# A change to a kernel

A Trainium2 kernel in Tile. Each change is traced through the code before it is run; then its result is given, and at the end why.

## The inputs

From the reference program:

~~~python
D_MODEL = 1024
BATCH = 1
SEQ = 1024
DEPTH = 1
NSA_HEADS = 8
NSA_KV_GROUPS = 2
NSA_HEAD_DIM = 64
CMP_BLOCK = 32
CMP_STRIDE = 16
CMP_HIDDEN = 128
SEL_BLOCK = 64
SEL_TOPK = 8
WINDOW = 512
Q_BLOCK = 128
GLA_HEADS = 4
GLA_DK = 64
GLA_DV = 128
GLA_CHUNK = 64
GLA_LOWRANK = 16
GLA_TAU = 16.0
D_FF = 2816
EPS = 1e-6
NEG_INF = -1e30
FORCE = 1e9
NSA_Q_W = NSA_HEADS * NSA_HEAD_DIM
NSA_KV_W = NSA_KV_GROUPS * NSA_HEAD_DIM
GLA_K_W = GLA_HEADS * GLA_DK
GLA_V_W = GLA_HEADS * GLA_DV
D_MIX = NSA_Q_W + GLA_V_W
IN_SPLITS = (NSA_Q_W, NSA_KV_W, NSA_KV_W, NSA_KV_W, NSA_KV_W, NSA_KV_W, NSA_KV_W, NSA_HEADS * 3, GLA_K_W, GLA_K_W, GLA_V_W, GLA_V_W, GLA_LOWRANK)
D_IN_PROJ = sum(IN_SPLITS)
kernel_name = 'nsa_gla_macaron_hybrid'
_drawn_inputs = setup_inputs
def setup_inputs(seed: int = 0) -> dict:
    key = jax.random.key(seed)
    ks = jax.random.split(key, 24)
    f32 = jnp.float32
    def nrm(k, shape, scale):
        return jax.random.normal(k, shape, f32) * scale
    def gain(k, n):
        return 1.0 + 0.02 * jax.random.normal(k, (DEPTH, n), f32)
    L = DEPTH
    return {
        'x': nrm(ks[0], (BATCH, SEQ, D_MODEL), 1.0),
        'ffn1_norm': gain(ks[1], D_MODEL),
        'ffn1_w_gate': nrm(ks[2], (L, D_MODEL, D_FF), D_MODEL ** -0.5),
        'ffn1_w_up': nrm(ks[3], (L, D_MODEL, D_FF), D_MODEL ** -0.5),
        'ffn1_w_down': nrm(ks[4], (L, D_FF, D_MODEL), D_FF ** -0.5),
        'mix_norm': gain(ks[5], D_MODEL),
        'w_in': nrm(ks[6], (L, D_MODEL, D_IN_PROJ), D_MODEL ** -0.5),
        'nsa_pe_k': nrm(ks[7], (L, CMP_BLOCK, NSA_HEAD_DIM), 0.02),
        'nsa_w1_k': nrm(ks[8], (L, CMP_BLOCK * NSA_HEAD_DIM, CMP_HIDDEN), (CMP_BLOCK * NSA_HEAD_DIM) ** -0.5),
        'nsa_w2_k': nrm(ks[9], (L, CMP_HIDDEN, NSA_HEAD_DIM), CMP_HIDDEN ** -0.5),
        'nsa_pe_v': nrm(ks[10], (L, CMP_BLOCK, NSA_HEAD_DIM), 0.02),
        'nsa_w1_v': nrm(ks[11], (L, CMP_BLOCK * NSA_HEAD_DIM, CMP_HIDDEN), (CMP_BLOCK * NSA_HEAD_DIM) ** -0.5),
        'nsa_w2_v': nrm(ks[12], (L, CMP_HIDDEN, NSA_HEAD_DIM), CMP_HIDDEN ** -0.5),
        'gla_w_a2': nrm(ks[13], (L, GLA_LOWRANK, GLA_K_W), GLA_LOWRANK ** -0.5),
        'gla_b_a': nrm(ks[14], (L, GLA_K_W), 0.1),
        'gla_norm': gain(ks[15], GLA_DV),
        'w_out': nrm(ks[16], (L, D_MIX, D_MODEL), D_MIX ** -0.5),
        'ffn2_norm': gain(ks[17], D_MODEL),
        'ffn2_w_gate': nrm(ks[18], (L, D_MODEL, D_FF), D_MODEL ** -0.5),
        'ffn2_w_up': nrm(ks[19], (L, D_MODEL, D_FF), D_MODEL ** -0.5),
        'ffn2_w_down': nrm(ks[20], (L, D_FF, D_MODEL), D_FF ** -0.5),
        'final_norm': 1.0 + 0.02 * jax.random.normal(ks[21], (D_MODEL,), f32),
    }
def setup_inputs(seed=0):
    import zlib
    import numpy as np
    out = dict(_drawn_inputs(seed))
    spreads = {}
    factors = {'ffn1_norm': 5.148,
     'mix_norm': 3.223,
     'nsa_pe_k': 200.0,
     'nsa_pe_v': 200.0,
     'gla_b_a': 3.404,
     'gla_norm': 21.069,
     'ffn2_norm': 29.276,
     'final_norm': 20.714}
    for name, (base, spread) in spreads.items():
        noise = np.random.default_rng([zlib.crc32(name.encode()), seed]).standard_normal(out[name].shape)
        drawn = base * np.exp(spread * noise) if base else spread * noise
        out[name] = __import__('jax').numpy.asarray(drawn.astype(out[name].dtype))
    for name, factor in factors.items():
        out[name] = (out[name] * factor).astype(out[name].dtype)
    return out
~~~

## The kernel

This version passes the check below. Parts that the changes do not touch are left out, as marked.

~~~python
from contextlib import ExitStack
import concourse.bass as bass
import concourse.tile as tile
from concourse import mybir
F32 = mybir.dt.float32
R32 = mybir.dt.float32r
BF = mybir.dt.bfloat16
I32 = mybir.dt.int32
AF = mybir.ActivationFunctionType
OP = mybir.AluOpType
AX = mybir.AxisListType
PSUM = bass.MemoryType.PSUM
D = 1024
T = 1024
KT = 8
FT = 22
EPS = 1e-6
NEG = -1e30
class Layer:
    def __init__(self, ctx, tc, ins, out, dbg):
        self.ctx, self.tc, self.nc = ctx, tc, tc.nc
        self.ins, self.out, self.dbg = ins, out, dbg
        nc = self.nc
        pool = lambda name, bufs=1, **kw: ctx.enter_context(tc.tile_pool(name=name, bufs=bufs, **kw))
        self.const = pool("const")
        self.ident = self.const.tile([128, 128], F32, name="ident")
        self.ones = self.const.tile([128, 1], F32, name="ones")
        self.gains = self.const.tile([128, 4, KT], F32, name="gains")
        self.mhalf = self.const.tile([128, 4], F32, name="mhalf")
# ... lines 30 to 32 left out
        self.ps = pool("ps", 1, space=PSUM)
# ... lines 34 to 36 left out
        self.side, self.owed, self.turn = [], 0, False
        ctx.enter_context(tc.manual_schedule())
    def tick(self, n=1):
        for _ in range(n):
            self.settle()
            if self.owed and (self.turn or not self.side):
                self.owed -= 1
                self.fetch()
                self.turn = False
            elif self.side:
                self.turn = True
                try:
                    next(self.side[0])
                except StopIteration:
                    self.side.pop(0)
    def drain(self):
        while self.side:
            self.tick()
    def later(self, n):
        self.owed += n
    def weight(self, i):
        while self.wnext <= i:
            self.owed -= 1
            self.fetch()
        if any(w is self.wtile[i] for w, _ in self.wrest):
            self.settle()
        return self.wtile[i]
    def load_consts(self):
        nc = self.nc
        nc.vector.memset(self.ones, 1.0)
        nc.vector.memset(self.mhalf, -0.5)
        nc.gpsimd.dma_start(self.ident, self.ins["c_ident"])
        nc.gpsimd.dma_start(self.gains, self.ins["gains"])
        self.cg = self.const.tile([128, 256], F32, name="cg")
        nc.gpsimd.dma_start(self.cg, self.ins["c_gla"])
        self.gn = self.const.tile([128, 128], F32, name="gn")
        nc.gpsimd.dma_start(self.gn, self.ins["gla_norm"].to_broadcast([128, 128]))
    def open_inner(self, h=[]):
        self.inner = self.inner or ExitStack()
        pool = lambda name, bufs: self.inner.enter_context(self.tc.tile_pool(name=name, bufs=bufs))
        self.ring = [pool(f"w{i}", 2) for i in range(3)]
        hp = pool("hp", 1)
        return h + [hp.tile([128, 2, KT, 512], R32, name=f"h{i}") for i in range(len(h), 2)]
    def open_half(self):
        self.inner = ExitStack()
        hp = self.inner.enter_context(self.tc.tile_pool(name="h0p", bufs=1))
        return [hp.tile([128, 2, KT, 512], R32, name="h0")]
    def close_inner(self):
        self.inner.close()
        self.inner = None
    def pair(self):
        return self.ps.tile([128, 2, 512], F32, name="pair", tag="s", bufs=2)
    def one_bank(self, i):
        return self.ps.tile([128, 512], F32, name="bank", tag=f"b{i}")
    def bank(self):
        self.nbank += 1
        return self.one_bank(self.nbank % 3)
    def split(self, hi, lo, src):
        self.nc.scalar.activation(hi, src, AF.Copy)
        self.nc.vector.tensor_tensor(lo, src, hi.bitcast(F32), OP.subtract)
    def mm3(self, ps, w, x, first, last):
        mm = self.nc.tensor.matmul
        mm(ps, w[0], x[0], start=first, stop=False, skip_group_check=True)
        mm(ps, w[0], x[1], start=False, stop=False, skip_group_check=True)
        mm(ps, w[1], x[0], start=False, stop=last, skip_group_check=True)
    def weights(self, srcs):
        self.wsrc, self.wraw, self.wtile, self.wrest, self.wnext = list(srcs), {}, {}, [], 0
    def raws(self, i):
        for j in range(i, min(i + 3, len(self.wsrc))):
            if j not in self.wraw:
                self.wraw[j] = self.raw.tile([128, 1024], F32, name="raw", tag="raw")
                self.nc.sync.dma_start(self.wraw[j], self.wsrc[j])
    def fetch(self, n=1):
        for _ in range(n):
            i = self.wnext
            if i >= len(self.wsrc):
                return
            self.raws(i)
            w = self.ring[i % 6 // 2].tile([128, 2, 1024], R32, name="w", tag="w")
            self.settle()
            self.nc.scalar.activation(w[:, 0], self.wraw[i], AF.Copy)
            self.wrest.append((w, self.wraw[i]))
            self.wtile[i] = w
            self.wnext += 1
    def settle(self):
        for w, raw in self.wrest:
            self.nc.vector.tensor_tensor(w[:, 1], raw, w[:, 0].bitcast(F32), OP.subtract)
        self.wrest = []
    def squares(self, st, x, half, k, eng):
        nc = self.nc
        ts = slice(half * 512, half * 512 + 512)
        n = st["n"] = st.get("n", 0) + 1
        sq = self.nt.tile([128, 512], F32, name="acc", bufs=1) if n == 1 else self.nt.tile([128, 512], F32, name="sq")
        nc.scalar.activation(sq, x[:, k, ts], AF.Square)
        st.setdefault("sums", []).append(sq)
        if n > 2:
            acc, prev, _ = st["sums"]
            eng.tensor_tensor(acc, acc, prev, OP.add)
            del st["sums"][1]
    def rms(self, st):
# ... lines 137 to 143 left out
        v = self.small.tile([128, 4], F32, name="v")
        nc.vector.tensor_scalar(v, ss, 1.0 / D, EPS, op0=OP.mult, op1=OP.add)
        r = self.small.tile([128, 4], F32, name="r")
# ... lines 147 to 154 left out
    def norm(self, st, x, h, which, half):
# ... lines 156 to 161 left out
        for k in range(KT + 1):
            if rest:
                rest[0].tensor_tensor(*rest[1:], OP.subtract)
            if k < KT:
                hf = self.nt.tile([128, 512], F32, name="hf")
# ... lines 167 to 171 left out
    def ffn(self, x, h, w, post):
        nc, tc = self.nc, self.tc
        with ExitStack() as ctx:
            tmp = ctx.enter_context(tc.tile_pool(name="tmp", bufs=2))
            ap = ctx.enter_context(tc.tile_pool(name="ap", bufs=2))
            NC = FT // 2
            def gidx(c, j):
                return w + (4 * c if c < 2 else 6 * c - 2) + 2 * j
            def didx(c, j):
                return w + (6 * c + 8 if c < NC - 1 else 6 * NC - 2) + j
            def act(c, j, half, a):
                p = self.pair()
                t = tmp.tile([128, 512], F32, name="t")
# ... lines 185 to 195 left out
                self.split(a[:, 0], a[:, 1], t)
            def down(c, a, half, last=False, last_chunk=False):
                ts = slice(half * 512, half * 512 + 512)
                for ot in range(KT):
# ... lines 200 to 214 left out
            for c in range(NC):
                a = {(j, half): ap.tile([128, 2, 512], R32, name=f"a{j}{half}")
# ... lines 217 to 237 left out
    def fm(self, i, cols, h, half):
        p, w = self.bank(), self.weight(i)
        for k in range(KT):
            ks = slice(k * 128, k * 128 + cols)
            self.mm3(p[:cols], (w[:, 0, ks], w[:, 1, ks]), (h[half][:, 0, k], h[half][:, 1, k]),
                     k == 0, k == KT - 1)
            if k % 2:
                self.tick()
        return p
    def tm(self, p, ws, n, h, i, ks=range(KT), first=True, last=True):
# ... lines 248 to 250 left out
        for k in ks:
# ... lines 252 to 258 left out
            if k % 2:
                self.tick()
    def gates_and_decays(self, gsT, gates, la, wa):
        nc = self.nc
        pg = self.pair()[:, 0].rearrange("p (i c) -> p i c", i=8)
# ... lines 264 to 266 left out
        nc.vector.tensor_scalar(gates, gates, 0.5, 0.5, op0=OP.mult, op1=OP.add)
# ... lines 268 to 280 left out
        nc.scalar.activation(la, la, AF.Exp, scale=-1.0)
        yield
        nc.scalar.activation(la, la, AF.Ln, bias=1.0)
# ... lines 284 to 288 left out
    def gla(self, h, qk, la, gv, wr, og_dram, one, work):
        nc, tc, ins = self.nc, self.tc, self.ins
        triu, amask, gn = self.cg[:, :128], self.cg[:, 128:].bitcast(I32), self.gn
        S = [one.tile([128, 2, 256], F32, name=f"S{i}") for i in range(2)]
        A_sb = [one.tile([128, 4, 128], F32, name=f"A{i}") for i in range(2)]
        qz = [one.tile([128, 2, 2, 128], F32, name=f"qz{i}") for i in range(2)]
        for t in S[:1] + A_sb + qz:
            nc.vector.memset(t, 0.0)
        def decay(i):
            ts = slice(i * 128, i * 128 + 128)
            st = D[i] = {"p": self.pair()}
            b = st["p"][:, 0, :256].rearrange("p (a t) -> p a t", a=2)
            for pr in range(2):
                nc.tensor.matmul(b[:, pr], la[:, i, pr * 128:pr * 128 + 128], triu,
                                 start=(pr == 0), stop=(pr == 1), skip_group_check=True)
            return b
        def decay2(i, b):
            ts = slice(i * 128, i * 128 + 128)
            eb = work.tile([128, 2, 128], F32, name="eb", bufs=3)
            nc.scalar.activation(eb, b, AF.Exp)
            ki = work.tile([128, 2, 128], F32, name="ki")
            nc.scalar.activation(ki, b, AF.Exp, scale=-1.0)
            bl = work.tile([128, 4, 1], F32, name="bl")
            b4 = b.rearrange("p a (c t) -> p (a c) t", c=2)
            nc.vector.tensor_copy(bl, b4[:, :, 63:64])
            es = work.tile([128, 4, 64], F32, name="es")
# ... lines 315 to 320 left out
        def decay3(i):
            ts = slice(i * 128, i * 128 + 128)
            for j in range(2):
                s = slice(j * 64, j * 64 + 64)
                nc.gpsimd.tensor_tensor(qz[i % 2][s, :, j], qk[s, 0:2, ts], D[i]["eb"][s], OP.mult)
        def scores(i, p):
            A = p[:, 1].rearrange("p (h t) -> p h t", h=4)
            for pr in range(2):
                nc.tensor.matmul(A[:, 2 * pr:2 * pr + 2], D[i]["ki"][:, pr], qz[i % 2][:, pr],
                                 start=True, stop=True)
            kp = p[:, 0, 256:].rearrange("p (a t) -> p a t", a=2)
            for pr in range(2):
                nc.tensor.transpose(kp[:, pr], D[i]["kst"][:, pr], self.ident)
            return A, kp
        def scores2(i, A, kp):
            am = A_sb[i % 2]
            nc.vector.copy_predicated(am, amask[:, None, :].to_broadcast([128, 4, 128]), A)
            kt = work.tile([128, 2, 128], F32, name="kt")
            nc.scalar.activation(kt, kp, AF.Copy)
            D[i].update(am=am, kt=kt)
        def update(kt, v):
            kv = self.pair().rearrange("p c (a v) -> p c a v", a=2)
            for c in range(2):
                cs = slice(c * 64, c * 64 + 64)
                for pr in range(2):
                    nc.tensor.matmul(kv[:, c, pr], kt[cs, pr], v[cs, pr * 256:pr * 256 + 256],
                                     start=True, stop=True)
            return kv
        def inter(i, c, o, eb, kv):
            cs = slice(c * 64, c * 64 + 64)
            if i or c:
                for hd in range(4):
                    nc.tensor.matmul(o[cs, hd], qz[i % 2][:, hd // 2, hd % 2, cs],
                                     S[c][:, hd // 2, hd % 2 * 128:hd % 2 * 128 + 128],
                                     start=False, stop=(c == 1 and hd == 3), skip_group_check=True)
            if i < 7 or c == 0:
                for pr in range(2):
                    nc.vector.scalar_tensor_tensor(S[1 - c][:, pr], S[c][:, pr],
                                                   eb[:, pr, c * 64 + 63:c * 64 + 64], kv[:, c, pr],
                                                   op0=OP.mult, op1=OP.add)
        def finish(i, o, sg):
            og = self.nt.tile([128, 512], F32, name="acc", bufs=1).rearrange("p (h t) -> p h t", h=4)
            nc.scalar.activation(og, o, AF.Square)
            ss = work.tile([128, 4], F32, name="ss")
            nc.vector.tensor_reduce(ss, og, AX.X, OP.add)
            nc.vector.tensor_scalar(ss, ss, 4.0 / 128, 4.0 * EPS, op0=OP.mult, op1=OP.add)
            nc.gpsimd.tensor_tensor(ss, ss, self.mhalf, OP.pow)
            og = self.nt.tile([128, 512], F32, name="sq").rearrange("p (h t) -> p h t", h=4)
            for hd in range(4):
                nc.vector.scalar_tensor_tensor(og[:, hd], o[:, hd], ss[:, hd:hd + 1], sg[:, hd],
                                               op0=OP.mult, op1=OP.mult)
            return og
        def out(i, og):
            pT = self.one_bank(3)
            for hd in range(4):
                nc.tensor.transpose(pT[:, hd * 128:hd * 128 + 128], og[:, hd], self.ident)
            ot = work.tile([128, 2, 512], R32, name="ot", bufs=1)
            self.split(ot[:, 0], ot[:, 1], pT)
            half, ts = i // 4, slice(i % 4 * 128, i % 4 * 128 + 128)
            for s in range(2):
                nc.sync.dma_start(og_dram[half][:, s, 4:8, ts],
                                  ot[:, s].bitcast(F32).rearrange("p (h t) -> p h t", h=4))
        def lead():
            for i in range(2):
                b = decay(i)
                decay2(i, b)
                yield
                decay3(i)
                yield
                yield
            p = self.pair()
            sc = scores(0, p)
            scores2(0, *sc)
            yield
# ... lines 395 to 397 left out
        for i in range(8):
# ... lines 399 to 420 left out
            sg = work.tile([128, 4, 128], F32, name="sg", bufs=1)
# ... lines 422 to 434 left out
    def compress(self, X, K1c, K2c, Vc, one):
        nc, tc, ins = self.nc, self.tc, self.ins
        kx = one.tile([128, 64], F32, name="kx")
# ... lines 438 to 442 left out
        W = []
        for b in range(2):
            W.append([one.tile([128, 16, 128], F32, name="w1"), one.tile([128, 64], F32, name="w2"),
                      one.tile([128, 16], F32, name="pe")])
# ... lines 447 to 449 left out
        for b, (w1, w2, pe) in enumerate(W):
# ... lines 451 to 460 left out
            pb = one.tile([128, 1], F32, name="pb")
            nc.vector.tensor_copy(pb, p[:, 128:129])
            z = one.tile([128, 126], F32, name="z")
            nc.vector.tensor_scalar(z, p[:, :126], pb, None, op0=OP.add)
            u = one.tile([128, 126], F32, name="u")
# ... lines 466 to 471 left out
            c = one.tile([64, 128], F32, name="c")
# ... lines 473 to 481 left out
            else:
# ... lines 483 to 486 left out
                for g in range(2):
                    s = slice(g * 64, g * 64 + 63)
                    cg = c[:63, g * 64:g * 64 + 64]
                    hi = one.tile([64, 64], R32, name="hi")
# ... lines 491 to 493 left out
    def queries(self, w, q0, h, Q1d, Q2d, K2, masks, st):
        nc, tc, ins = self.nc, self.tc, self.ins
        cm, idb, cs = masks
        kx = st.tile([128, 1024], F32, name="kx")
        nc.sync.dma_start(kx[64:], ins["c_kx"])
        nc.sync.dma_start(cs, ins["c_sel"])
        def fill():
            for b in range(2):
                for g in range(2):
                    if b == 0:
                        nc.gpsimd.tensor_copy(K2[b, g][64:], kx[64:])
                    else:
                        nc.gpsimd.tensor_copy(K2[b, g][64:96], kx[64:96])
                        nc.gpsimd.memset(K2[b, g][96:].bitcast(F32), 0.0)
            ca = st.tile([128, 1024], F32, name="kx")[:, :768]
            nc.sync.dma_start(ca, ins["c_mask"])
            nc.gpsimd.tensor_copy(cm, ca)
            nc.gpsimd.tensor_copy(idb, self.ident)
        for r in range(4):
            for half in range(2):
                p = self.fm(w + r, 128, h, half) if r else q0[half]
                q = st.tile([128, 2, 512], R32, name="q", bufs=2)
                qf = st.tile([128, 512], F32, name="qf", bufs=2)
                nc.scalar.activation(qf, p, AF.Copy, scale=0.125)
                self.split(q[:, 0], q[:, 1], qf)
                bs = slice(half * 4, half * 4 + 4)
                for g in range(2):
                    for dst, part, s in ((Q1d, 0, 0), (Q1d, 64, 1), (Q2d, 0, 0)):
                        nc.sync.dma_start(dst[bs, part:part + 64, r, g].rearrange("b p t -> p b t"),
                                          q[g * 64:g * 64 + 64, s].bitcast(F32).rearrange("p (b t) -> p b t", b=4))
            self.later(1)
            if r == 0:
                fill()
    def keys(self, w, h, K1, K2, V):
        nc = self.nc
        for b in range(2):
# ... lines 530 to 547 left out
    def attention(self, queries, first, K1, K2, V, K1c, K2c, Vc, gates, og_dram, h0, masks):
        nc, tc, ins = self.nc, self.tc, self.ins
        with ExitStack() as ctx:
            pp = ctx.enter_context(tc.tile_pool(name="pp", bufs=6))
            tp = ctx.enter_context(tc.tile_pool(name="tp", bufs=5))
            one = ctx.enter_context(tc.tile_pool(name="one", bufs=1))
            sp = ctx.enter_context(tc.tile_pool(name="sp", bufs=2))
# ... lines 555 to 560 left out
            selT = one.tile([128, 2, 128], F32, name="selT")
            nc.vector.memset(selT, 0.0)
            cnt = [0, 0]
            def tbank():
                cnt[0] += 1
                return self.one_bank(cnt[0] % 2)
            def cmp(b, Q1, Q2, res):
                s = self.one_bank(3).rearrange("p (h n) -> p h n", h=8)
                nc.tensor.matmul(s, idb, mc[:, b, None, :].to_broadcast([128, 8, 64]), start=True, stop=False,
                                 skip_group_check=True)
                for r in range(4):
                    for g in range(2):
                        i = 2 * r + g
                        nc.tensor.matmul(s[:, i], Q1[:, r, g], K1c[:, g], start=False, stop=False,
                                         skip_group_check=True)
                        nc.tensor.matmul(s[:, i], Q2[:, r, g], K2c[:, g], start=False, stop=(i == 7),
                                         skip_group_check=True)
                    yield
                yield
                nm = sp.tile([128, 8], F32, name="nm")
                nc.vector.tensor_reduce(nm, s, AX.X, OP.max)
                yield
                p = sp.tile([128, 8, 64], F32, name="pc", bufs=1)
                nc.vector.tensor_tensor(p, s, nm[:, :, None].to_broadcast([128, 8, 64]), OP.subtract)
                yield
                yield
                nc.scalar.activation(p, p, AF.Exp)
                yield
                yield
                den = sp.tile([128, 8], F32, name="den")
                nc.vector.tensor_reduce(den, p, AX.X, OP.add)
                yield
                nc.vector.reciprocal(den, den)
                if b == 0:
                    nc.vector.tensor_scalar(den, den, valid, None, op0=OP.mult)
                gc = sp.tile([128, 8], F32, name="gc")
                nc.vector.tensor_copy(gc.rearrange("p (r g) -> p r g", g=2),
                                      gates[:, b, :24].rearrange("p (g r c) -> p r g c", g=2, r=4)[:, :, :, 0])
                wide = lambda t: t[:, :, None].to_broadcast([128, 8, 64])
                if b >= 4:
                    nc.gpsimd.tensor_tensor(p, p, wide(den), OP.mult)
                    pg = sp.tile([128, 8, 64], F32, name="pg", bufs=1)
                    nc.gpsimd.tensor_tensor(pg, p, wide(gc), OP.mult)
                    yield
                    yield from select(b, p, Q2)
                else:
                    nc.vector.tensor_tensor(gc, gc, den, OP.mult)
                    pg = p
                    nc.gpsimd.tensor_tensor(pg, p, wide(gc), OP.mult)
                    for _ in range(4):
                        yield
                pT = self.one_bank(3)
                for r in range(4):
                    nc.tensor.transpose(pT[:, r * 128:r * 128 + 128],
                                        pg[:, 2 * r:2 * r + 2].rearrange("p g n -> p (g n)"), self.ident)
                yield
                pt = tp.tile([128, 2, 512], R32, name="pct", tag="pct", bufs=2)
                nc.scalar.activation(pt[:, 0], pT, AF.Copy)
                yield
                nc.vector.tensor_tensor(pt[:, 1], pT, pt[:, 0].bitcast(F32), OP.subtract)
                res["pc"] = pt
            def select(b, p, Q2):
                yield
                ip = sp.tile([128, 2, 16, 4], F32, name="ip", bufs=1)
                pr = p.rearrange("p (r g) n -> p g n r", g=2)
                nc.vector.tensor_reduce(ip.rearrange("p g s f -> p g (s f)"), pr, AX.X, OP.add)
                yield
                im = sp.tile([128, 2, 16], F32, name="im")
                nc.vector.tensor_reduce(im, ip, AX.X, OP.add)
                nc.vector.tensor_tensor(im[:, :, 1:], im[:, :, 1:], ip[:, :, :15, 3], OP.add)
                nc.vector.tensor_tensor(im, im, keep[:, b - 4, None, :].to_broadcast([128, 2, 16]), OP.mult)
                nc.vector.tensor_tensor(im, im, add[:, b - 4, None, :].to_broadcast([128, 2, 16]), OP.add)
                yield
                sel = selT[:, :, 96:112]
                rk = sp.tile([128, 2, 16], F32, name="rk")
                for g in range(2):
                    vi = im[:, g, None, :].to_broadcast([128, 16, 16])
                    vj = im[:, g, :, None].to_broadcast([128, 16, 16])
                    c1 = sp.tile([128, 16, 16], F32, name="c1", bufs=1)
                    c2 = sp.tile([128, 16, 16], F32, name="c2", bufs=1)
                    nc.vector.tensor_tensor(c1, vi, vj, OP.is_equal)
                    yield
                    nc.vector.tensor_tensor(c2, vi, vj, OP.is_gt)
                    nc.gpsimd.tensor_tensor(c1, c1, tri, OP.mult)
                    nc.gpsimd.tensor_tensor(c1, c1, c2, OP.add)
                    yield
                    yield
                    nc.vector.tensor_reduce(rk[:, g], c1, AX.X, OP.add)
                    yield
                nc.vector.tensor_scalar(sel, rk, 7.5, NEG, op0=OP.is_ge, op1=OP.mult)
                for _ in range(4):
                    yield
                sT = self.one_bank(3)
                for g in range(2):
                    nc.tensor.transpose(sT[:, g * 128:g * 128 + 128], selT[:, g], self.ident)
                yield
                for g in range(2):
                    nc.vector.tensor_copy(Q2[96:, :, g],
                                          sT[96:, None, g * 128:g * 128 + 128].to_broadcast([32, 4, 128]))
                    yield
            def soft(b, br, r, g, Q1, Q2):
                lo = max(0, b - 4) if br else 0
                n = (b + 1 - lo) * 128
                nch = 2 if n > 512 else 1
                w = n // nch
                s = self.pair()
                for c in range(nch):
                    k0 = lo * 128 + c * w
                    for q, kk in ((Q1, K1), (Q2, K2)):
                        nc.tensor.matmul(s[:, c, :w], q[:, r, g], kk[br, g][:, k0:k0 + w], start=(q is Q1),
                                         stop=False, skip_group_check=True)
                masks = [(n - 128, md)]
                if br and b >= 4:
                    masks.append((0, mw))
                for m0, m in masks:
                    c = m0 // w
                    o0 = m0 - c * w
                    nc.tensor.matmul(s[:, c, o0:o0 + 128], idb, m, start=False, stop=True, skip_group_check=True)
                sv = s[:, :nch, :w]
                p = pp.tile([128, 640 if br else 1024], F32, name="p", tag=f"p{br}")
                den = sp.tile([128, 1], F32, name="den1", bufs=4)
                nm = sp.tile([128, 1], F32, name="nm1", bufs=4)
                def top():
                    nc.vector.tensor_reduce(nm, sv, AX.XY, OP.max, negate=True)
                def exp():
                    nc.scalar.activation(p[:, :n].rearrange("p (c w) -> p c w", c=nch), sv, AF.Exp, bias=nm,
                                         accum_out=den)
                def scale():
                    hd = g * 4 + r
                    gt = gates[:, b, hd * 3 + 1 + br:hd * 3 + 2 + br]
                    rd = sp.tile([128, 1], F32, name="rd", bufs=4)
                    nc.vector.reciprocal(rd, den)
                    nc.gpsimd.tensor_scalar(p[:, :n], p[:, :n], rd, gt, op0=OP.mult, op1=OP.mult)
                return dict(p=p, lo=lo, nk=n // 128, top=top, exp=exp, scale=scale)
            mm = nc.tensor.matmul
            late, slot = [], [0]
            def flush(keep=0):
                while len(late) > keep:
                    if keep and late[0][0] and ends and ends[-1][1] == slot[0]:
                        return
                    late.pop(0)[1]()
            def tiles(b, br, g, P, st):
                lo, nk = P[0]["lo"], P[0]["nk"]
                def step(k):
                    cnt[0] += 1
                    t = self.one_bank(cnt[0] % 2)
                    for r in range(4):
                        nc.tensor.transpose(t[:, r * 128:r * 128 + 128], P[r]["p"][:, k * 128:k * 128 + 128],
                                            self.ident)
                    yield
                    pt = tp.tile([128, 2, 512], R32, name="pt", tag="pt")
                    nc.scalar.activation(pt[:, 0], t, AF.Copy)
                    yield
                    nc.vector.tensor_tensor(pt[:, 1], t, pt[:, 0].bitcast(F32), OP.subtract)
                    def product():
                        if br and k == 0:
                            st["o", g] = self.one_bank(2)
                            for i in range(2):
                                mm(st["o", g], Vc[:, g], st["pc"][:, i], start=(i == 0), stop=False,
                                   skip_group_check=True)
                        o, v = st["o", g], V[:, lo + k, 2 * br + g]
                        last = not br and k == nk - 1
                        mm(o, v, pt[:, 0], start=False, stop=False, skip_group_check=True)
                        mm(o, v, pt[:, 1], start=False, stop=last, skip_group_check=True)
                        if last:
                            ends.append((collect(b, g, o), slot[0]))
                            next(ends[-1][0])
                    late.append((br and k == 0, product))
                    yield
                return [step(k) for k in range(nk)]
            def collect(b, g, o):
                f = self.nt.tile([128, 512], F32, name="sq")
                nc.scalar.activation(f, o, AF.Copy)
                yield
                lo = self.nt.tile([128, 512], F32, name="hf")[:64]
                nc.scalar.activation(lo, f[64:], AF.Copy)
                yield
                nc.gpsimd.tensor_tensor(lo, f[:64], lo, OP.add)
                yield
                hi = self.nt.tile([128, 512], F32, name="hf")[:64]
                nc.scalar.activation(hi.bitcast(R32), lo, AF.Copy)
                yield
                nc.gpsimd.tensor_tensor(lo.bitcast(R32), lo, hi, OP.subtract)
                half, ts = b // 4, slice(b % 4 * 128, b % 4 * 128 + 128)
                eng = nc.gpsimd if (b, g) == (7, 1) else nc.sync
                for s, t in enumerate((hi, lo)):
                    eng.dma_start(og_dram[half][g * 64:g * 64 + 64, s, 0:4, ts],
                                  t.rearrange("p (r t) -> p r t", r=4))
            ends = []
            LAG = 3
            Q = {b: first[b] for b in range(2)}
            res = {b: {} for b in range(8)}
            self.side.append(cmp(0, *Q[0], res[0]))
            units = [(b, g, br, r) for b in range(8) for g in range(2) for br in (1, 0) for r in range(4)]
            def step_ends():
                for e in list(ends):
                    if next(e[0], ends) is ends:
                        ends.remove(e)
            def scores(n):
                if n >= len(units):
                    return None
                b, g, br, r = units[n]
                if r == 0 and br and g == 0 and b:
                    self.drain()
                    if b < 7:
                        Q[b + 1] = queries(b + 1)
                return soft(b, br, r, g, *Q[b])
            work, done, prev, P = [], [], None, {}
            nxt = scores(0)
            for n, (b, g, br, r) in enumerate(units):
                cur, slot[0] = nxt, n
                for d in done:
                    d[0] += 1
                if done and done[0][0] > LAG:
                    work += done.pop(0)[1]
                    quota, owed = len(work) / 4, 0.5
                take = []
                if work:
                    owed += quota
                    take = [work.pop(0) for _ in range(min(int(owed), len(work)))]
                    owed -= len(take)
                def side():
                    if b < 7:
                        self.tick()
                cur["top"]()
                if prev:
                    prev["scale"]()
                for t in 2 * take[:2]:
                    next(t)
                cur["exp"]()
                side()
                for t in take[:2]:
# ... lines 793 to 802 left out
                step_ends()
                P.setdefault((b, g, br), []).append(cur)
                if r == 3:
                    done.append([0, tiles(b, br, g, P[b, g, br], res[b])])
                if b < 7:
                    if br and r == 2 and g == 0:
                        self.side.append(cmp(b + 1, *Q[b + 1], res[b + 1]))
                if (b, g, br, r) == (7, 0, 1, 0):
                    self.weights(self.wproj)
                    self.raws(0)
                if (b, g, br, r) == (5, 0, 1, 0):
                    for s in range(2):
                        for k in range(0, KT, 4):
                            nc.gpsimd.dma_start(h0[:, s, k:k + 4], og_dram[0][:, s, k:k + 4])
            prev["scale"]()
            for _, d in done:
                work += d
            for t in work:
                for _ in t:
                    pass
                flush(2)
                step_ends()
            flush()
        return step_ends, ends
    def mixer(self, x, h, w, free_x, new_x):
        nc, tc, ins = self.nc, self.tc, self.ins
        xs = self.xs
        Q1d = self.dram.tile([8, 128, 4, 2, 128], F32, name="Q1d")
        Q2d = self.dram.tile([8, 64, 4, 2, 128], F32, name="Q2d")
        og = [self.dram.tile([128, 2, KT, 512], F32, name=f"og{i}") for i in range(2)]
        gates, K1c, K2c, Vc = self.gates, self.K1c, self.K2c, self.Vc
        with ExitStack() as c2:
            gp = c2.enter_context(tc.tile_pool(name="gp", bufs=1))
            la = gp.tile([128, 8, 256], F32, name="la")
            qk = gp.tile([128, 4, T], F32, name="qk")
            with ExitStack() as c1:
                one = c1.enter_context(tc.tile_pool(name="one", bufs=1))
                gsT = one.tile([64, T], F32, name="gsT")
                unit = one.tile([64, 1], F32, name="unit")
                nc.gpsimd.dma_start(unit, ins["c_unit"])
                X = [one.tile([128, 2, 512], F32, name=f"X{b}") for b in range(2)]
                def ev(i, half, p):
                    ts = slice(half * 512, half * 512 + 512)
                    if i == 0:
                        nc.scalar.activation(gsT[:, ts], p[:64], AF.Identity, bias=unit)
                    elif i > 2:
                        nc.scalar.activation(qk[:, i - 3, ts], p, AF.Copy, scale=0.125 if i < 5 else 1.0)
                    else:
                        p2 = p.rearrange("p (t e) -> p t e", e=2)
                        for g in range(2):
                            for e in range(2):
                                f = nc.vector.tensor_copy if e else nc.scalar.copy
                                f(X[i - 1][e * 64:e * 64 + 64, g, half * 256:half * 256 + 256],
                                  p2[g * 64:g * 64 + 64, :, e])
                for half in range(2):
                    if half:
                        self.drain()
                    for i in range(3 if half else 5):
                        ev(i, half, self.fm(w + i, 64 if i == 0 else 128, h, half))
                        if half:
                            self.later(1)
                free_x()
                cp = c1.enter_context(tc.tile_pool(name="cp", bufs=2))
                wa = cp.tile([32, 256], F32, name="wa", bufs=1)
                nc.gpsimd.dma_start(wa, ins["w_a2"])
                comp = self.compress(X, K1c, K2c, Vc, cp)
                next(comp)
                self.side += [self.gates_and_decays(gsT, gates, la, wa), comp]
                for i, half in ((3, 1), (4, 1), (5, 0), (5, 1), (6, 0), (6, 1)):
                    ev(i, half, self.fm(w + i, 128, h, half))
# ... lines 873 to 875 left out
            gq = c2.enter_context(tc.tile_pool(name="gq", bufs=1))
            work = c2.enter_context(tc.tile_pool(name="work", bufs=2))
            gv = gq.tile([128, 8, 512], F32, name="gv")
            gla = self.gla(h, qk, la, gv, w + 11, og, gq, work)
            next(gla)
            for i in range(8):
# ... lines 882 to 888 left out
            for half in range(2):
                self.nbank = 2 * half + 1
                q0.append(self.fm(w + 15, 128, h, half))
            for _ in gla:
                pass
        with ExitStack() as c3:
            kp = c3.enter_context(tc.tile_pool(name="kp", bufs=1, side="right"))
            K1 = {(b, g): kp.tile([128, T], R32, name=f"K1{b}{g}") for b in range(2) for g in range(2)}
            K2 = {(b, g): kp.tile([128, T], R32, name=f"K2{b}{g}") for b in range(2) for g in range(2)}
            vp = c3.enter_context(tc.tile_pool(name="vp", bufs=1, side="right"))
            V = vp.tile([128, 8, 4, 128], R32, name="V")
            cm = vp.tile([128, 768], BF, name="cm")
            idb = vp.tile([128, 128], BF, name="idb")
            cs = vp.tile([128, 4 * 32 + 256 + 1], F32, name="cs")
            masks = cm, idb, cs
            with tc.tile_pool(name="st", bufs=1, side="right") as st:
                self.queries(w + 15, q0, h, Q1d, Q2d, K2, masks, st)
            qp = c3.enter_context(tc.tile_pool(name="qp", bufs=2, side="right"))
            def queries(b):
                Q1 = qp.tile([128, 4, 2, 128], R32, name="Q1")
                Q2 = qp.tile([128, 4, 2, 128], R32, name="Q2")
                nc.gpsimd.dma_start(Q1, Q1d[b])
                nc.gpsimd.dma_start(Q2[:64], Q2d[b])
                nc.gpsimd.dma_start(Q2[64:], ins["c_qx"][b])
                return Q1, Q2
# ... lines 914 to 936 left out
    def dump(self, name, t):
        if name in self.dbg:
            self.nc.sync.dma_start(self.dbg[name], t)
    def run(self, ffn=True):
        nc, tc, ins = self.nc, self.tc, self.ins
        st = [None]
        def new_x():
            st[0] = ExitStack()
            p = st[0].enter_context(tc.tile_pool(name="xp", bufs=1, side="right"))
            return p.tile([128, KT, T], F32, name="x")
        def free_x():
            st[0].close()
        def order(w):
            r = [w[f, m] for f in range(4) for m in range(2)]
            for c in range(FT // 2 - 1):
                r += [w[2 * c + j, 2] for j in range(2)]
                if c + 2 < FT // 2:
                    r += [w[2 * c + 4 + j, m] for j in range(2) for m in range(2)]
            return r + [w[FT - 2, 2], w[FT - 1, 2]]
        self.gates = self.const.tile([128, 8, 32], F32, name="gates")
        self.K1c = self.const.tile([128, 2, 64], R32, name="K1c")
        self.K2c = self.const.tile([128, 2, 64], R32, name="K2c")
        self.Vc = self.const.tile([128, 2, 128], R32, name="Vc")
# ... lines 960 to 973 left out
        def first(half):
            for k in range(KT):
                self.squares(ns[half], x, half, k, nc.vector)
                yield
            self.fetch(2)
            yield from self.norm(ns[half], x, h, 0, half)
# ... lines 980 to 984 left out
        self.xs = self.dram.tile([128, KT, T], F32, name="xs")
        def post(half, ot):
            self.squares(ns2[half], x, half, ot, nc.gpsimd if half else nc.vector)
            if ot % 4 == 3:
                ts, ks = slice(half * 512, half * 512 + 512), slice(ot - 3, ot + 1)
                nc.sync.dma_start(self.xs[:, ks, ts], x[:, ks, ts])
            if ot == KT - 1:
                self.drain()
                self.side.append(self.norm(ns2[half], x, h, 1, half))
# ... lines 994 to 1009 left out
        def finish(half):
            ts = slice(half * 512, half * 512 + 512)
            yield from self.rms(ns4[half])
            for k in range(KT):
                nc.vector.scalar_tensor_tensor(x[:, k, ts], x[:, k, ts], self.gains[:, 3, k:k + 1],
                                               ns4[half]["rb"], op0=OP.mult, op1=OP.mult)
                nc.sync.dma_start(self.out[:, k, ts], x[:, k, ts])
                if k % 2:
                    yield
        def post2(half, ot):
            self.squares(ns4[half], x, half, ot, nc.vector)
            if ot == KT - 1:
                self.side.append(finish(half))
# ... lines 1023 to 1026 left out
def build(tc, ins, out, dbg=None, **kw):
    with ExitStack() as ctx:
        Layer(ctx, tc, ins, out, dbg or {}).run(**kw)
# ... lines 1030 to 1042 left out
    at = dict(q=0, kc=512, vc=640, ks=768, vs=896, kw=1024, vw=1152, gn=1280, gq=1304, gk=1560, gv=1816,
              gr=2328, ga=2840)
# ... lines 1045 to 1049 left out
    tiles = [feat(np.concatenate([col("ga", 0, 16), zero(16), col("gn", 0, 24), zero(72)], 1))]
# ... lines 1051 to 1077 left out
    same = (i[:, None] <= i[None]) & (i[:, None] // 64 == i[None] // 64)
# ... lines 1079 to 1111 left out
def kernel(**inputs):
# ... lines 1113 to 1117 left out
    for name, a in pack(inputs).items():
        arrays[f"in_{name}_dram"] = a
        ins[name] = nc.dram_tensor(f"in_{name}_dram", a.shape, mybir.dt.from_np(a.dtype),
                                   kind="ExternalInput").ap()
    out = nc.dram_tensor("out_0_dram", (128, KT, T), F32, kind="ExternalOutput").ap()
# ... lines 1123 to 1128 left out
~~~

## The check

Each version is built for the chip and then run in the instruction-level simulator with its race detector on. The run must end, and the outputs must be finite and agree with the reference within bounds. A version can fail by a data race, a semaphore race, a deadlock, NaN or inf, wrong values, a read of memory that it has not written, or a refusal by the build. The simulator fills memory that was never written with NaN and refuses most reads of bytes that still belong to an earlier tile. Tile gives a tile its slot at its first write; tiles of one tag take their slots in the order in which the code first writes them, while other ready work may be reordered; a deadlock over slots is found when the kernel is built.

## Change 1, to the kernel above

~~~diff
--- before.py
+++ after.py
@@ -658,40 +658,51 @@
                     nc.vector.tensor_copy(Q2[96:, :, g],
                                           sT[96:, None, g * 128:g * 128 + 128].to_broadcast([32, 4, 128]))
                     yield
-            def soft(b, br, r, g, Q1, Q2):
+            def soft(b, br, rs, g, Q1, Q2):
                 lo = max(0, b - 4) if br else 0
                 n = (b + 1 - lo) * 128
+                nr = len(rs)
                 nch = 2 if n > 512 else 1
                 w = n // nch
                 s = self.pair()
-                for c in range(nch):
-                    k0 = lo * 128 + c * w
-                    for q, kk in ((Q1, K1), (Q2, K2)):
-                        nc.tensor.matmul(s[:, c, :w], q[:, r, g], kk[br, g][:, k0:k0 + w], start=(q is Q1),
-                                         stop=False, skip_group_check=True)
-                masks = [(n - 128, md)]
-                if br and b >= 4:
-                    masks.append((0, mw))
-                for m0, m in masks:
-                    c = m0 // w
-                    o0 = m0 - c * w
-                    nc.tensor.matmul(s[:, c, o0:o0 + 128], idb, m, start=False, stop=True, skip_group_check=True)
-                sv = s[:, :nch, :w]
-                p = pp.tile([128, 640 if br else 1024], F32, name="p", tag=f"p{br}")
-                den = sp.tile([128, 1], F32, name="den1", bufs=4)
-                nm = sp.tile([128, 1], F32, name="nm1", bufs=4)
+                for i, r in enumerate(rs):
+                    for c in range(nch):
+                        k0 = lo * 128 + c * w
+                        for q, kk in ((Q1, K1), (Q2, K2)):
+                            nc.tensor.matmul(s[:, i + c, :w], q[:, r, g], kk[br, g][:, k0:k0 + w], start=(q is Q1),
+                                             stop=False, skip_group_check=True)
+                    masks = [(n - 128, md)]
+                    if br and b >= 4:
+                        masks.append((0, mw))
+                    for m0, m in masks:
+                        c = i + m0 // w
+                        o0 = m0 % w
+                        nc.tensor.matmul(s[:, c, o0:o0 + 128], idb, m, start=False, stop=True, skip_group_check=True)
+                sv = s[:, :nr * nch, :w]
+                if nr * n > 640 or (nr == 1 and not br):
+                    p = pp.tile([128, 1024], F32, name="p", tag="p0")
+                else:
+                    p = pp.tile([128, 640], F32, name="p", tag="p1")
+                p = p[:, :nr * n].rearrange("p (r n) -> p r n", r=nr)
+                den = sp.tile([128, 2], F32, name="den1", bufs=4)
+                nm = sp.tile([128, 2], F32, name="nm1", bufs=4)
                 def top():
-                    nc.vector.tensor_reduce(nm, sv, AX.XY, OP.max, negate=True)
+                    if nr == 1:
+                        nc.vector.tensor_reduce(nm[:, :1], sv, AX.XY, OP.max, negate=True)
+                    else:
+                        nc.vector.tensor_reduce(nm, sv, AX.X, OP.max, negate=True)
                 def exp():
-                    nc.scalar.activation(p[:, :n].rearrange("p (c w) -> p c w", c=nch), sv, AF.Exp, bias=nm,
-                                         accum_out=den)
+                    for i in range(nr):
+                        nc.scalar.activation(p[:, i].rearrange("p (c w) -> p c w", c=nch), sv[:, i * nch:i * nch + nch],
+                                             AF.Exp, bias=nm[:, i:i + 1], accum_out=den[:, i:i + 1])
                 def scale():
-                    hd = g * 4 + r
-                    gt = gates[:, b, hd * 3 + 1 + br:hd * 3 + 2 + br]
-                    rd = sp.tile([128, 1], F32, name="rd", bufs=4)
-                    nc.vector.reciprocal(rd, den)
-                    nc.gpsimd.tensor_scalar(p[:, :n], p[:, :n], rd, gt, op0=OP.mult, op1=OP.mult)
-                return dict(p=p, lo=lo, nk=n // 128, top=top, exp=exp, scale=scale)
+                    rd = sp.tile([128, 2], F32, name="rd", bufs=4)
+                    nc.vector.reciprocal(rd[:, :nr], den[:, :nr])
+                    for i, r in enumerate(rs):
+                        hd = g * 4 + r
+                        gt = gates[:, b, hd * 3 + 1 + br:hd * 3 + 2 + br]
+                        nc.gpsimd.tensor_scalar(p[:, i], p[:, i], rd[:, i:i + 1], gt, op0=OP.mult, op1=OP.mult)
+                return dict(p=[p[:, i] for i in range(nr)], lo=lo, nk=n // 128, top=top, exp=exp, scale=scale)
             mm = nc.tensor.matmul
             late, slot = [], [0]
             def flush(keep=0):
@@ -701,11 +712,12 @@
                     late.pop(0)[1]()
             def tiles(b, br, g, P, st):
                 lo, nk = P[0]["lo"], P[0]["nk"]
+                heads = [p for u in P for p in u["p"]]
                 def step(k):
                     cnt[0] += 1
                     t = self.one_bank(cnt[0] % 2)
                     for r in range(4):
-                        nc.tensor.transpose(t[:, r * 128:r * 128 + 128], P[r]["p"][:, k * 128:k * 128 + 128],
+                        nc.tensor.transpose(t[:, r * 128:r * 128 + 128], heads[r][:, k * 128:k * 128 + 128],
                                             self.ident)
                     yield
                     pt = tp.tile([128, 2, 512], R32, name="pt", tag="pt")
@@ -747,11 +759,11 @@
                     eng.dma_start(og_dram[half][g * 64:g * 64 + 64, s, 0:4, ts],
                                   t.rearrange("p (r t) -> p r t", r=4))
             ends = []
-            LAG = 3
             Q = {b: first[b] for b in range(2)}
             res = {b: {} for b in range(8)}
             self.side.append(cmp(0, *Q[0], res[0]))
-            units = [(b, g, br, r) for b in range(8) for g in range(2) for br in (1, 0) for r in range(4)]
+            units = [(b, g, br, rs) for b in range(8) for g in range(2) for br in (1, 0)
+                     for rs in (((0, 1), (2, 3)) if b < 4 else ((0,), (1,), (2,), (3,)))]
             def step_ends():
                 for e in list(ends):
                     if next(e[0], ends) is ends:
@@ -759,21 +771,21 @@
             def scores(n):
                 if n >= len(units):
                     return None
-                b, g, br, r = units[n]
-                if r == 0 and br and g == 0 and b:
+                b, g, br, rs = units[n]
+                if rs[0] == 0 and br and g == 0 and b:
                     self.drain()
                     if b < 7:
                         Q[b + 1] = queries(b + 1)
-                return soft(b, br, r, g, *Q[b])
+                return soft(b, br, rs, g, *Q[b])
             work, done, prev, P = [], [], None, {}
             nxt = scores(0)
-            for n, (b, g, br, r) in enumerate(units):
+            for n, (b, g, br, rs) in enumerate(units):
                 cur, slot[0] = nxt, n
                 for d in done:
                     d[0] += 1
-                if done and done[0][0] > LAG:
+                if done and done[0][0] > (3 if b > 4 else 2):
                     work += done.pop(0)[1]
-                    quota, owed = len(work) / 4, 0.5
+                    quota, owed = len(work) * len(rs) / 4, 0.5
                 take = []
                 if work:
                     owed += quota
@@ -781,7 +793,7 @@
                     owed -= len(take)
                 def side():
                     if b < 7:
-                        self.tick()
+                        self.tick(len(rs))
                 cur["top"]()
                 if prev:
                     prev["scale"]()
@@ -802,15 +814,15 @@
                 prev = cur
                 step_ends()
                 P.setdefault((b, g, br), []).append(cur)
-                if r == 3:
+                if rs[-1] == 3:
                     done.append([0, tiles(b, br, g, P[b, g, br], res[b])])
                 if b < 7:
-                    if br and r == 2 and g == 0:
+                    if br and 2 in rs and g == 0:
                         self.side.append(cmp(b + 1, *Q[b + 1], res[b + 1]))
-                if (b, g, br, r) == (7, 0, 1, 0):
+                if (b, g, br, rs[0]) == (7, 0, 1, 0):
                     self.weights(self.wproj)
                     self.raws(0)
-                if (b, g, br, r) == (5, 0, 1, 0):
+                if (b, g, br, rs[0]) == (5, 0, 1, 0):
                     for s in range(2):
                         for k in range(0, KT, 4):
                             nc.gpsimd.dma_start(h0[:, s, k:k + 4], og_dram[0][:, s, k:k + 4])
~~~

### Trace

1. The diff in order.
 - `soft` takes a tuple `rs`. It fills bank `i + c` of the pair tile (tag `s`, 2 slots) and picks tag `p0` or `p1` by size. `den1`, `nm1` and `rd` widen to [128, 2], `exp` and `scale` loop over heads, and `top` reduces for one head or for the pair.
 - `tiles` flattens the units into `heads`.
 - `LAG` goes. `units` holds head pairs for b < 4 and single heads after that.
 - `scores` passes `rs`. The pop threshold becomes 3 if b > 4, else 2, and `quota` is multiplied by `len(rs)`.
 - `side` ticks `len(rs)` times.
 - The `r` tests become tests on `rs`.

2. Score indices. For b=0, n=128, nch=1 and w=128: head 0 fills bank 0 and head 1 bank 1, and the mask goes to c=i, o0=0%128=0. For b=3, w=512 and o0=384, ending at 512. For b=4, br=1: lo=0, n=640, nch=2, w=320; mask 512 gives c=1, o0=192, ending at 320, and mask 0 gives c=0. For b=7, br=0: n=1024, w=512; mask 896 gives c=1, o0=384. A pair always has nch=1, so `i + c` stays at most 1.

3. Does the second head's `start=True` wipe the first head's sums? The Trainium skill's PSUM page says that clearing covers only the 2 KiB bank holding the output. Each head has a bank to itself (512 fp32), so the first head's bits survive.

4. Softmax operands. For pairs `sv` is [128, 2, w] and reduces over X into `nm` [128, 2]. For b >= 4 it is [128, 2, w] over XY into `nm[:, :1]`. Each `exp` reads `sv[:, i*nch:i*nch+nch]`, has as many elements as `p[:, i]` split by c, and puts its sum in `den[:, i:i+1]`. The unwritten second columns for single heads are never read, because `reciprocal` stops at `:nr`. GpSimd's `scale` touches only SBUF, with two fp32 pointer scalars. Shapes and engines agree.

5. Tags. Pair sizes nr*n are 256, 512, 768, 1024 for b=0..3, so b=0,1 use `p1` (at most 640) and b=2,3 use `p0`. Single heads use `p1` for br=1 (640) and `p0` for br=0. Both tags keep their sizes, so the large tiles do not grow, and the [128, 2] tiles add a few bytes at most.

6. Can six `p` slots deadlock, now that both branches share one tag for b < 4? Take a group of units n-1 and n. It is appended with 0 at unit n, counts 1, 2, 3, and 3 > 2 pops it at n+3. Takes with owed=0.5 are:
 - nk=1: 1 at n+3.
 - nk=2: quota 1, takes 1, 1.
 - nk=3: quota 1.5, takes 2, 1.
 - nk=4: quota 2, takes 2, 2.

 All transposes are therefore emitted by n+4. Tiles n-1 to n+4 fill the six slots, and the write at n+5 reuses the slot of n-1, whose readers are already in the program. It is exact, with none to spare; a threshold of 3 would not fit. That suspicion ends on the new threshold.

7. The 3→4 border, with n the last b=3 unit. Group (3,1,1), units n-3 and n-2, pops at n+1 with quota 1 and takes 1 and 1. At n+3 group (3,1,0) joins: work is 6, quota 1.5, takes 2, 1, 2, 1, finished at n+6. The next `p0` writes are n+5 to n+8, reusing n-5, n-4, n-3, n-2. The first two were transposed by n, the others by n+3. Units n+1 to n+4 use `p1`, idle since b=1. No cycle appears.

8. Inside b=4 a group of four pops at n+3 and its five steps go 1, 2, 1, 1 by n+6; the same-tag unit that reuses its first slot is n+7. At 4→5 the threshold is 3: group (4,1,0) pops at N+4 and its last take is at N+7. There `for t in 2 * take[:2]` emits the transposes before `cur["exp"]()` writes the reused slot. For later b the schedule equals the old one.

9. Does `st["pc"]` exist when the first product runs? `cmp(0)` needs 18 `next` calls (yields: 5, 1, 2, 2, 1, 4, 1, 1, then the end). The b=0 steps are taken at units 4, 6, 8 and 10. The flush call inside the loop lies in lines 793 to 802, left out; if it keeps two, as the printed tail does, the first product runs at unit 8. The call of `scores(8)` is also in those lines; made in unit 7, as `nxt` requires, it calls `drain`, which finishes `cmp(0)`. Ticks per head are as before, and the first take falls at head 8 in both versions, so the margin is kept for another keep value too.

10. `pct` has two slots: must (0,1,1)'s product precede `cmp(2)`'s write? That product runs at unit 12, when (1,0,1) appends. `cmp(2)` enters at unit 9 and needs 17 calls; even at six per unit, four of them before the product in unit 12, it has sixteen by then. The order holds.

11. Do collects overlap in `hf`? With keep two, ends come at about units 10, 13, 17; the smallest gap is 3. One collect writes `lo` at e, adds at e+1, writes `hi` at e+2 and issues its DMAs at e+3. `step_ends` walks the list in order, so the older finishes before the newer writes `lo`, and the older `f` was last read at e+1. No cycle follows even with few buffers.

12. `pt` has five slots. At most two steps are taken per unit, as b=7 already did. At n+8 the guard in `flush` may hold three products; one more take makes four. That fits.

13. Queries and order. `cmp(b+1)` enters at unit 1 of a paired b, where `Q[b+1]` exists: from `first` for b=0, from `scores` otherwise. `queries(b+1)` follows every `soft` of b-1 and the drain of `cmp(b)`, so its two slots rotate safely. `heads` is P[0] then P[1], that is 0, 1, 2, 3, matching the transposes. The `h0` load at b=5 comes after collect (3,1), near n+8 in b=4. Whether lines 793 to 802 still name `r` cannot be seen.

14. Weighing: no fault was found. The riskiest new access is `exp` of unit n+5 into the slot of n-1 for b < 4; it is closed by `done[0][0] > (3 if b > 4 else 2)` with the doubled `quota`. The small remaining doubt is the omitted loop lines. The forecast is that the version passes.

Verdict before the run: it passes the check (chance of passing: 88 in 100).

### Result

The version passed the check.

## Why change 1 passed

A near version deadlocked:

~~~text
DeadlockException: Deadlock detected!
Tile p_8338 (needed by I-8360, InstActivation from kernel.py::696) is waiting for a slot of tag 'p1' of pool 'pp' (bufs=6); all of that tag's slots are held by p_8123, p_8161, p_8191, p_8216, p_8258, p_8300.
Tile pair_8394 (needed by I-8395, InstMatmult from kernel.py::672) is waiting for a slot of tag 's' of pool 'ps' (bufs=2); all of that tag's slots are held by pair_8332, pair_8362.
If the tiles on a line above must be live at the same time, raise bufs= for their tag or give some of them another tag.
  line 1136, in kernel: with tile.TileContext(nc) as tc:
~~~

From that version to this one:

~~~diff
--- before.py
+++ after.py
@@ -680,5 +680,5 @@
                         nc.tensor.matmul(s[:, c, o0:o0 + 128], idb, m, start=False, stop=True, skip_group_check=True)
                 sv = s[:, :nr * nch, :w]
-                if nr * n > 640:
+                if nr * n > 640 or (nr == 1 and not br):
                     p = pp.tile([128, 1024], F32, name="p", tag="p0")
                 else:
@@ -760,5 +760,4 @@
                                   t.rearrange("p (r t) -> p r t", r=4))
             ends = []
-            LAG = 3
             Q = {b: first[b] for b in range(2)}
             res = {b: {} for b in range(8)}
@@ -785,5 +784,5 @@
                 for d in done:
                     d[0] += 1
-                if done and done[0][0] > LAG:
+                if done and done[0][0] > (3 if b > 4 else 2):
                     work += done.pop(0)[1]
                     quota, owed = len(work) * len(rs) / 4, 0.5
~~~

The near version failed in block 4, where single heads have n = 640 in both branches. `if nr * n > 640 or (nr == 1 and not br):` sends its br=0 tiles to `p0`, so the four br=1 and four br=0 units use separate sets of six slots.

The near version tested only `nr * n > 640`, so both branches took `p1`. Take a group ending at unit n: its tiles are n-3 to n, and n+1 and n+2 fill the six slots. Unit n+3 needs the slot of n-3, but with `LAG = 3` the group pops only at n+4, and its five steps are taken as 1, 2, 1, 1 up to n+7. The transposes of the last four steps come later on the tensor queue, behind score matmuls such as I-8395, which wait for pairs held through the stalled exponential.

The message fits: if ids count tiles and instructions together, pair_8332 to p_8338 leaves five matmuls between, the count of a block 4 br=0 head (four plus one mask). That unit is likely the third br=0 head.

The rule, from code and message: with each engine's order fixed by `manual_schedule`, a slot's last reader must not stand on its own queue behind work that waits, directly or through other engines, on its reuse. Threshold 2 with the near version's tag test would pop at n+3 and take one of five steps, so it would not have sufficed (not run).

On a chip. No chip run of this version is shown, and a pass in the simulator leaves that open.

The trace in hindsight. The forecast was right. Steps 5 and 8 decided it: `p0` for single br=0 heads, and slot reuse in block 4 at n+7 after transposes done by n+6.

Step 6 is false in "It is exact, with none to spare; a threshold of 3 would not fit". With 3 the group pops at n+4, and for nk 2 to 4 finishes at n+5, whose transposes precede the exponential there; with 2 it finishes at n+4, one unit early.

Step 14 repeats this by calling the threshold part of what closes the risk for b < 4; there the doubled `quota` closes it at either threshold, and the tag condition, which changes nothing for pairs, closes the one in block 4.

Step 1's "by size" leaves out the branch test `(nr == 1 and not br)`, which decides the tag in block 4; step 5 has it right.

Steps 9 to 13 rested on the left-out loop lines, steps 9 to 12 with an assumed flush keep. The pass shows that nothing there breaks, a stale `r` included, but not what the keep is.

To carry over. When units change size and their tile's tag follows a size test, check each block at the boundary size: count the tiles written to that tag before the first one's last reader is issued, against `bufs`.
